# A change to a kernel

A Trainium2 kernel in Tile. Each change is traced through the code before it is run; then its result is given, and at the end why.

## The inputs

From the reference program:

~~~python
D_MODEL = 1024
BATCH = 1
SEQ = 1024
DEPTH = 1
CTX_LEN = 256
GRID_W = 64
EPS = 1e-6
N_MOD = 6
MLA_HEADS = 8
Q_LORA = 256
KV_LORA = 128
QK_NOPE = 128
QK_ROPE = 64
V_DIM = 128
ROPE_THETA = 10000.0
ATTN_SCALE = (QK_NOPE + QK_ROPE) ** -0.5
Q_BLOCK = 128
D_INNER = 2 * D_MODEL
SSD_HEADDIM = 64
SSD_HEADS = D_INNER // SSD_HEADDIM
SSD_GROUPS = 4
HEADS_PER_GROUP = SSD_HEADS // SSD_GROUPS
D_STATE = 128
CONV_W = 5
CONV_DIM = D_INNER + 2 * SSD_GROUPS * D_STATE
CHUNK = 128
D_FF = -(-8 * D_MODEL // (3 * 256)) * 256
IN_SIZES = (Q_LORA, KV_LORA, QK_ROPE, D_INNER, CONV_DIM, 2 * SSD_HEADS, 2 * D_MODEL)
D_IN_PROJ = sum(IN_SIZES)
kernel_name = "hybrid_mla_ssd_dit_layer"
_first_inputs = setup_inputs
_narrow_inputs = setup_inputs
~~~

The reference program's inputs, by name, type and shape:

~~~text
x: float32 [1, 1024, 1024]
c: float32 [1, 1024]
ctx: float32 [1, 256, 1024]
c_ctx: float32 [1024]
w_ada: float32 [1, 1024, 6144]
b_ada: float32 [1, 6144]
w_norm_mix: float32 [1, 1024]
w_in: float32 [1, 1024, 7680]
w_q_norm: float32 [1, 256]
w_uq: float32 [1, 256, 1536]
w_kv_norm: float32 [1, 128]
w_ukv: float32 [1, 128, 2048]
conv_w: float32 [1, 5, 3072]
conv_b: float32 [1, 3072]
dt_bias: float32 [1, 2, 32]
a_log: float32 [1, 2, 32]
d_skip: float32 [1, 32]
w_ssd_norm: float32 [1, 2048]
w_o_mla: float32 [1, 1024, 1024]
w_o_ssd: float32 [1, 2048, 1024]
w_out: float32 [1, 1024, 1024]
w_norm_ffn: float32 [1, 1024]
w_ffn_in: float32 [1, 1024, 5632]
w_ffn_down: float32 [1, 2816, 1024]
w_norm_final: float32 [1024]
~~~

## The kernel

This version passes the check below. Parts that the changes do not touch are left out, as marked.

~~~python
import math
from contextlib import ExitStack
import numpy as np
import concourse.bass as bass
import concourse.tile as tile
from concourse import mybir
from concourse._compat import with_exitstack
F32 = mybir.dt.float32
F32R = mybir.dt.float32r
BF16 = mybir.dt.bfloat16
AF = mybir.ActivationFunctionType
ALU = mybir.AluOpType
AX = mybir.AxisListType
PSUM = bass.MemoryType.PSUM
DRAM = bass.MemoryType.DRAM
P = 128
D = 1024
T = 1024
TCX = 256
NT = T // P
NC = NT + TCX // P
TA = T + TCX
KD = D // P
EPS = 1e-6
GRID_W = 64
H = 8
ROPE = 64
ATTN_SCALE = (128 + 64) ** -0.5
DIN = 2048
G = 4
R = 8
HD = 64
NST = 128
FF = 2816
NFF = FF // P
THETA = 10000.0
C_WMIX, C_WFFN, C_WFIN, C_WQN, C_WKVN = 0, 8, 16, 24, 26
C_CONVW, C_CONVB, C_WSSD, C_BADA, C_C, C_DSK = 27, 147, 171, 187, 235, 251
C_N = 267
K_ID, K_ONE, K_SEL2, K_UP, K_LO, K_CK, K_SK, K_CS = 0, 128, 256, 258, 386, 514, 770, 1026
K_N = 1026 + 2048
R_X, R_B = 0, 512
RA_N = 640
R_BT, R_CT, R_XD, R_SZ = 0, 128, 256, 768
RB_N = 1280
NU, NW, NE = 80, 20, 4
ZG_A, ZG_B, ZG_C, ZG_D, ZG_E = 0, 2, 5, 6, 0
@with_exitstack
def hybrid_layer(ctx, tc, ins, out):
    nc = tc.nc
    V, S, GP, PE, SY = nc.vector, nc.scalar, nc.gpsimd, nc.tensor, nc.sync
    def pool(name, bufs=1, space=None, side=None, es=ctx):
        kw = {"reuse_waits": "tile"}
        if space is not None:
            kw["space"] = space
        if space == DRAM:
            kw = {"space": DRAM}
        if side is not None:
            kw["side"] = side
        return es.enter_context(tc.tile_pool(name=name, bufs=bufs, **kw))
    cp = pool("const")
    esW = ExitStack()
    wp = pool("w", side="right", es=esW)
    dr = pool("dram", space=DRAM)
    xT_d = dr.tile([KD, P, T], F32, name="xT_d")
    mq_d = [dr.tile([4, P, TA], F32, name=f"mq_d{s}") for s in "hl"]
    csT_d = dr.tile([NT, 64, P], F32, name="csT_d")
    ra_d = [dr.tile([NC, P, RA_N], F32, name=f"ra_d{g}") for g in range(G)]
    rb_d = [dr.tile([NT, P, RB_N], F32, name=f"rb_d{g}") for g in range(G)]
    sb_d = [[dr.tile([P, 512], F32, name=f"sb_d{g}_{c}") for c in range(NT)] for g in range(G)]
    sf_d = [dr.tile([P, 512], F32, name=f"sf_d{g}") for g in range(G)]
    gT_d = [dr.tile([P, T], F32, name=f"gT_d{k}") for k in range(16)]
    oT_d = [dr.tile([P, T], F32, name=f"oT_d{k}") for k in range(H)]
    x1_d = [dr.tile([P, T], F32, name=f"x1_d{k}") for k in range(KD)]
    bt_d = [[dr.tile([P, 512], F32, name=f"bt_d{i}_{j}") for j in range(NFF // 2)] for i in range(7)]
    y2_d = [dr.tile([4, P, T], F32, name=f"y2_d{k}") for k in range(G)]
    kc = cp.tile([P, K_UP], F32, name="kc")
    cols = cp.tile([P, C_N], F32, name="cols")
# ... lines 79 to 83 left out
    epsc = cp.tile([P, 1], F32, name="epsc")
    V.memset(epsc, EPS)
    modt = cp.tile([P, 6, KD, 2], F32, name="modt")
    a1 = cp.tile([P, KD, 2], F32, name="a1")
    a2 = cp.tile([P, KD], F32, name="a2")
    def wload(src, scale=None):
        n = src.shape[-1]
        raw = wp.tile([P, n], F32, tag="wr", name="wraw", bufs=2)
        hi = wp.tile([P, n], F32R, tag="wh", name="whi", bufs=4)
        lo = wp.tile([P, n], F32R, tag="wl", name="wlo", bufs=4)
        SY.dma_start(raw, src)
        if scale is not None:
            r3 = raw.rearrange("p (k c) -> p k c", c=P)
            GP.tensor_tensor(r3, r3, bc3(scale, P), ALU.mult)
        S.activation(hi, raw, AF.Copy)
        V.tensor_tensor(lo, raw, hi, ALU.subtract)
        return hi, lo
# ... lines 101 to 111 left out
    wpos = [0]
    def wnext(ahead=2):
        i = wpos[0]
        wpos[0] += 1
        while len(wtiles) < min(i + 1 + ahead, len(wseq)):
            n, j, sc = wseq[len(wtiles)]
            wtiles.append(wload(ins[n][j], sc))
        return wtiles[i]
    def mm3(ps, sh, sl, mh, ml, first, last, more=False):
        PE.matmul(ps, lhsT=sh, rhs=mh, start=first, stop=False, skip_group_check=more)
        PE.matmul(ps, lhsT=sh, rhs=ml, start=False, stop=False, skip_group_check=more)
        PE.matmul(ps, lhsT=sl, rhs=mh, start=False, stop=last, skip_group_check=more)
    def bc3(ap, n):
        return ap.unsqueeze(2).to_broadcast([ap.shape[0], ap.shape[1], n])
    def hs(hf):
        return slice(hf * 512, hf * 512 + 512)
    def ada_cols(j, hf, pa, pc):
        S.activation(rows, pa, AF.Copy)
        for q in range(4):
            PE.matmul(pc[:, 2 * q : 2 * q + 2], lhsT=rows[:, q * P : q * P + P], rhs=sel2, start=True, stop=True)
        o = C_BADA + 8 * j + 4 * hf
        V.tensor_tensor(modt[:, j, 4 * hf : 4 * hf + 4], pc[:, 0:8].rearrange("p (b v) -> p b v", v=2),
                        bc3(cols[:, o : o + 4], 2), ALU.add)
    def ada_steps(j, wtile, pa, pc):
        for k in range(KD):
            w = wtile(ins["w_ada"][j * KD + k])
            i = k % 4
            for hf in range(2):
                PE.matmul(pa[hf][32 * i : 32 * i + 32, :], lhsT=lc[:, k, :], rhs=w[:, hs(hf)],
                          start=k < 4, stop=k >= 4, tile_position=(0, 32 * i))
            if k < KD - 1:
                yield
        for hf in range(2):
            ada_cols(j, hf, pa[hf], pc)
        yield
    def steps(it, n):
        for _ in range(n):
            if next(it, 0) == 0:
                return
    esH = ExitStack()
    hp = pool("hT", side="right", es=esH)
    hT = [[hp.tile([P, T], F32R, name=f"hT{s}{k}") for k in range(KD)] for s in "hl"]
    esHc = ExitStack()
    hcp = pool("hcT", side="right", es=esHc)
    hcT = [[hcp.tile([P, TCX], F32R, name=f"hcT{s}{k}") for k in range(KD)] for s in "hl"]
    esD = ExitStack()
    dp = pool("dtp", es=esD)
    dt_t = dp.tile([P, NC, 64], F32, name="dt_t")
    cs_t = dp.tile([P, NC, 64], F32, name="cs_t")
    wst_t = dp.tile([P, NC, 64], F32, name="wst_t")
    dec_t = dp.tile([P, NC, 64], F32, name="dec_t")
    lc = dp.tile([P, KD, 32], F32, name="lc")
    rows = dp.tile([P, 512], F32, name="rows")
    msk = dp.tile([P, 2 * P], F32, name="msk")
# ... lines 166 to 171 left out
    cs_ = ap_.tile([P, 16], F32, name="cs_")
# ... lines 173 to 177 left out
    def wada(src):
        na[0] += 1
        w = wp.tile([P, 1024], F32, tag=("wh", "wl")[na[0] % 2], name="wada", bufs=4)
        SY.dma_start(w, src)
        return w
    def ada_in(j, ps, wtile):
        return ada_steps(j, wtile, [ps.tile([P, 512], F32, tag="pa", name="pa", bufs=2) for _ in range(2)],
                         ps.tile([P, 512], F32, tag="pc", name="pc", bufs=1))
    def xraw(t):
        xr = ap_.tile([P, D], F32, tag="xr", name="xr", bufs=6)
        SY.dma_start(xr, ins["ctx"][(t - NT) * P : (t - NT + 1) * P] if t >= NT else ins["x"][t * P : t * P + P])
        return xr
    def xkeep(xr, xs):
        for q in range(2):
            pt = psA.tile([P, 512], F32, tag="ptx", name="ptx", bufs=2)
            for b in range(4):
                k = q * 4 + b
                PE.transpose(pt[:, b * P : b * P + P], xr[:, k * P : k * P + P], ident)
            S.activation(xs[:, q * 4 : q * 4 + 4], pt.rearrange("p (b l) -> p b l", l=P), AF.Copy)
    def xstore(t, xs):
        SY.dma_start(xT_d[:, :, t * P : t * P + P].rearrange("k p l -> p k l"), xs)
    def xscale(xr):
        st = ap_.tile([P, 2], F32, tag="st", name="st", bufs=12)
        sq = ap_.tile([P, D], BF16, tag="xsq", name="xsq", bufs=1)
        S.activation(sq, xr, AF.Square, accum_out=st[:, 0:1])
        S.activation(st[:, 1:2], st[:, 0:1], AF.Sqrt, scale=1.0 / D, bias=epsc)
        V.reciprocal(st[:, 1:2], st[:, 1:2])
        V.tensor_scalar(xr, xr, st[:, 1:2], None, ALU.mult)
    def modulated(hf, xn):
        n = len(xn) * P
        v = 0 if hf < 2 else 1
        for k in range(KD):
            pt = psA.tile([P, 512], F32, tag="pt", name="pt", bufs=3)
            for i, x_ in enumerate(xn):
                PE.transpose(pt[:, i * P : i * P + P], x_[:, k * P : k * P + P], ident)
            hf32 = ap_.tile([P, 512], F32, tag="hf32", name="hf32", bufs=2)
# ... lines 214 to 228 left out
    for t in range(4):
        xs_t.append(xp.tile([P, KD, P], F32, name=f"xs{t}"))
# ... lines 231 to 241 left out
    ck = bp.tile([P, NT, 32], F32, name="ck")
    sk = bp.tile([P, NT, 32], F32, name="sk")
    dtb = bp.tile([P, 64], F32, name="dtb")
    nega = bp.tile([P, 64], F32, name="nega")
    dr_ = bp.tile([P, NC, 64], F32, name="dr_")
    w1 = bp.tile([P, NC, 64], F32, name="w1")
    def misc_tile(t):
        c0 = 0 if t < NT else 256
        n = 512 - c0
        pm = psB.tile([P, 512], F32, tag="pm", name="pm", bufs=2)
# ... lines 252 to 259 left out
        mt = bp.tile([P, 512], F32, tag="mt", name="mt", bufs=3)
        st = bp.tile([P, 2], F32, tag="stb", name="stb", bufs=3)
        junk = bp.tile([P, 256], F32, tag="junkb", name="junkb", bufs=1)
# ... lines 263 to 274 left out
        if t < NT:
            r4 = bp.tile([P, 4, 32], F32, tag="r4", name="r4", bufs=2)
# ... lines 277 to 288 left out
    def misc_out(t, mt):
        b0 = 0 if t < NT else 2
        pt = psB.tile([P, 4, P], F32, tag="pt", name="ptb", bufs=1)
        for b in range(b0, 4):
            PE.transpose(pt[:, b, :], mt[:, b * P : b * P + P], ident)
        of = bp.tile([P, 4, P], F32, tag="of", name="of", bufs=2)
        oh = bp.tile([P, 4, P], F32R, tag="oh", name="oh", bufs=2)
        ol = bp.tile([P, 4, P], F32R, tag="ol", name="ol", bufs=2)
# ... lines 297 to 319 left out
    def xprep(t):
        if t < NT:
            xs = ap_.tile([P, KD, P], F32, tag="xs", name="xs", bufs=1)
            xkeep(xn_t[t], xs)
            xstore(t, xs)
        xscale(xn_t[t])
    pend = [None]
    def misc(t):
        mt = misc_tile(t)
        if pend[0] is not None:
            misc_out(*pend[0])
        pend[0] = (t, mt)
# ... lines 332 to 350 left out
    UW = T + 4 + TCX + 4
    def proj_block(w, pps):
        wh, wl = w
        for k in range(KD):
            c = slice(k * P, k * P + P)
            for hf in range(2):
                mm3(pps[hf], wh[:, c], wl[:, c], hT[0][k][:, hs(hf)], hT[1][k][:, hs(hf)], k == 0, k == KD - 1)
    def xbc_mm(b):
        w = wnext()
        pps = [ps1.tile([P, 512], F32, tag="pp", name="pp", bufs=5) for _ in range(2)]
        proj_block(w, pps)
        if b < 20:
            ppc = ps1.tile([P, 512], F32, tag="pp", name="ppc", bufs=5)
            for k in range(KD):
                c = slice(k * P, k * P + P)
                mm3(ppc[:, 0:TCX], w[0][:, c], w[1][:, c], hcT[0][k], hcT[1][k], k == 0, k == KD - 1)
            pps.append(ppc)
        return pps
# ... lines 369 to 374 left out
    S.activation(u_, ax, AF.Exp, scale=-1.0)
# ... lines 376 to 383 left out
    pcf = psB.tile([P, NC, 32], F32, tag="pm", name="pcf", bufs=2)
    pcb = psB.tile([P, NC, 32], F32, tag="pm", name="pcb", bufs=2)
# ... lines 386 to 389 left out
    for q in range(2):
        ptt = psB.tile([P, 5, 64], F32, tag="pm", name="ptt", bufs=2)
# ... lines 392 to 397 left out
    for q in range(2):
        pct = psB.tile([64, 4, P], F32, tag="pt", name="pct", bufs=1)
        for i in range(4):
            PE.transpose(pct[:, i, :], cs_t[:, q * 4 + i, :], ident)
        cst = bp.tile([64, 4, P], F32, tag="cst", name="cst", bufs=1)
# ... lines 403 to 405 left out
    esB.close()
    def h8(t_, dirn, g, t):
        o = dirn * 32 + g * R
        return t_[:, t, o : o + R]
    def v8(ap):
        return ap.rearrange("p (h q) -> p h q", q=HD)
    def weighted(g, t, dirn, xap):
        xw = sc.tile([P, 512], F32, tag="xw", name="xw", bufs=2)
        GP.tensor_tensor(v8(xw), v8(xap), bc3(h8(wst_t, dirn, g, t), HD), ALU.mult)
        return xw
    def chunk_state(g, t, dirn, s_prev, pst):
        sn = (s1p if dirn else sc).tile([P, 512], F32, tag=f"s{dirn}", name="sn", bufs=2)
        if s_prev is None:
            V.tensor_copy(sn, pst)
        else:
            GP.tensor_tensor(v8(sn), v8(s_prev), bc3(h8(dec_t, dirn, g, t), HD), ALU.mult)
            V.tensor_tensor(sn, sn, pst, ALU.add)
        return sn
    def split_lo(tag, src, lo=None):
        hi = s1p.tile([P, src.shape[-1]], F32R, tag=tag, name=tag, bufs=2)
        if lo is None:
            lo = src.bitcast(F32R)
        S.activation(hi, src, AF.Copy)
        V.tensor_tensor(lo, src, hi, ALU.subtract)
        return hi, lo
    def reverse_scan(g, new_ps):
# ... lines 432 to 434 left out
        def fetch(i):
            t, dirn = seq[i]
            if t not in cache or i > 3:
                xb = s1p.tile([P, RA_N], F32, tag="xb", name="xb", bufs=2)
                SY.dma_start(xb, ra_d[g][t])
                cache[t] = xb[:, R_X : R_X + 512], split_lo("bh", xb[:, R_B : R_B + P])
            xap, b_ = cache[t]
            xl = s1p.tile([P, 512], F32R, tag="xl", name="xl", bufs=2)
            return b_ + split_lo("xh", weighted(g, t, dirn, xap), xl)
# ... lines 444 to 455 left out
    with ExitStack() as es:
        p1 = pool("pc1", es=es)
        ps1b = pool("psC1b", space=PSUM, es=es)
        def ps_pt():
            return ps1b.tile([P, 512], F32, tag="pt", name="ptc", bufs=3)
        def xbc_conv(b, pps):
            nn = UW - 4 if b < 20 else T
            u = p1.tile([P, UW], F32, tag="u", name="u", bufs=2)
# ... lines 464 to 470 left out
            sv = p1.tile([P, UW - 4], F32, tag="sv", name="sv", bufs=2)
            def cw(j):
                o = C_CONVW + b * 5 + j
                return cols[:, o : o + 1]
# ... lines 475 to 479 left out
        def xbc_out(b, sv):
            sv3 = sv[:, 0:T].rearrange("p (c l) -> p c l", l=P)
            def trans(f_off, g):
                xt = p1.tile([P, NC, P], F32, tag="xt", name="xt", bufs=1)
                for q in range(3):
                    tl = range(4 * q, min(4 * q + 4, NC))
                    n = len(tl)
                    pt = ps_pt()
                    for i, t in enumerate(tl):
                        o = t * P if t < NT else T + 4 + (t - NT) * P
                        PE.transpose(pt[:, i * P : i * P + P], sv[:, o : o + P], ident)
                    (V.tensor_copy if q == 1 else S.copy)(
                        xt[:, 4 * q : 4 * q + n, :], pt[:, 0 : n * P].rearrange("p (c l) -> p c l", l=P))
                SY.dma_start(ra_d[g][:, :, f_off : f_off + P].rearrange("c p f -> p c f"), xt)
            def rb_store(off, src):
                SY.dma_start(rb_d[g][:, :, off : off + P].rearrange("c p f -> p c f"), src)
            if b < 16:
                g, bb = b // 4, b % 4
                trans(R_X + bb * P, g)
                xd = p1.tile([P, NT, P], F32, tag="xd", name="xd", bufs=1)
# ... lines 500 to 509 left out
        def ada_load():
            j, hf = halves[0]
            ws = []
            for k in range(KD):
                w = p1.tile([P, 512], F32, tag="wa2", name="wa2", bufs=8)
                S.dma_start(w, ins["w_ada"][j * KD + k][:, hs(hf)])
                ws.append(w)
            return ws
        def ada_half(ws):
            j, hf = halves.pop(0)
            pa = ps1.tile([P, 512], F32, tag="pp", name="pa", bufs=5)
            for k in range(KD):
                i = k % 4
                PE.matmul(pa[32 * i : 32 * i + 32, :], lhsT=lc[:, k, :], rhs=ws[k], start=k < 4, stop=k >= 4,
                          tile_position=(0, 32 * i))
            ada_cols(j, hf, pa, ps_pt())
# ... lines 526 to 570 left out
        for i in range(4):
            steps(scan, 3)
            steps(zg_steps(lambda: ps1.tile([P, 512], F32, tag="pp", name="pp", bufs=5),
                           lambda: p1.tile([P, T], F32, tag="xd", name="zt1", bufs=1)), 100)
# ... lines 575 to 577 left out
    with ExitStack() as es:
        p2 = pool("pc2", es=es)
        ps2 = pool("psC2", space=PSUM, es=es)
        def zg_all():
            for _ in range(28):
                yield from zg_steps(lambda: ps2.tile([P, 512], F32, tag="pp", name="pp2", bufs=3),
                                    lambda: p2.tile([P, T], F32, tag="zt", name="zt", bufs=1))
        zg = zg_all()
        def ld(tag, src, shape, bufs=2):
            t_ = p2.tile(shape, F32, tag=tag, name=tag, bufs=bufs)
            SY.dma_start(t_, src)
            return t_
        def load_in(i):
            g, t = i // NT, i % NT
            return dict(
                bc=ld("bc", rb_d[g][t][:, 0:R_XD], [P, R_XD], 4),
                cf=ld("cf", csT_d[t, g * R : g * R + R, :].partition_broadcast(P), [P, R, P]),
                cb=ld("cb", csT_d[t, 32 + g * R : 32 + g * R + R, :].partition_broadcast(P), [P, R, P]))
        def load_out(i, c):
            g, t = i // NT, i % NT
            c["sb"] = ld("sbt", sb_d[g][t], [P, 512])
            c["ra"] = ld("ra", ra_d[g][t], [P, RA_N])
            c["xz"] = ld("xz", rb_d[g][t][:, R_XD:RB_N], [P, RB_N - R_XD])
        def in_a(i, c):
# ... lines 602 to 604 left out
            c["xm"] = [p2.tile([P, 4, P], F32, tag="xm", name="xm", bufs=6) for _ in range(2)]
# ... lines 606 to 609 left out
            pg = ps2.tile([P, P], F32, tag="pg", name="pg", bufs=1)
            PE.matmul(pg, lhsT=bT, rhs=cT, start=True, stop=True)
            gw = p2.tile([P, 2, P], F32, tag="gw", name="gw", bufs=3)
# ... lines 613 to 622 left out
            ef = p2.tile([P, 2, 2, 2, P], F32, tag="ef", name="ef", bufs=3)
# ... lines 624 to 629 left out
        def in_b(i, c):
# ... lines 631 to 633 left out
            for hh in range(2):
                um = p2.tile([P, 4, P], F32, tag="um", name="um", bufs=3)
# ... lines 636 to 642 left out
        def out_a(i, c, sf):
# ... lines 644 to 647 left out
            for hh in range(2):
                py = ps2.tile([P, 2, 2, P], F32, tag="py", name="py", bufs=2)
# ... lines 650 to 654 left out
            if t < NT - 1:
                pst = ps2.tile([P, 512], F32, tag="pst", name="pst", bufs=1)
# ... lines 657 to 662 left out
            pyd = ps2.tile([P, 4, P], F32, tag="pyd", name="pyd", bufs=1)
# ... lines 664 to 672 left out
        def out_b(i, c):
            yt = p2.tile([P, 2, 2, P], F32, tag="yt", name="yt", bufs=2)
            V.tensor_tensor(yt, c["ef"][:, :, 0], c["pyd"].rearrange("p (a j) l -> p a j l", j=2), ALU.add)
            GP.tensor_tensor(yt, yt, c["xz"][:, R_SZ - R_XD : RB_N - R_XD].rearrange("p (a j l) -> p a j l", j=2, l=P), ALU.mult)
            return yt.rearrange("p a j l -> p (a j) l")
        def chunk_end(i, yt):
            g, t = i // NT, i % NT
            SY.dma_start(y2_d[g][:, :, t * P : t * P + P].rearrange("j p l -> p j l"), yt)
# ... lines 681 to 690 left out
        for i in range(n):
            if i % NT == 0:
                sf = sc.tile([P, 512], F32, tag="s0", name="sf", bufs=2)
                SY.dma_start(sf, sf_d[i // NT])
            c = cs.pop(i)
            steps(zg, ZG_A)
            sf = out_a(i, c, sf)
# ... lines 698 to 708 left out
        steps(zg, 1000)
    esD.close()
    esH.close()
    with ExitStack() as es:
        pf = pool("pd0", es=es)
        p3 = pool("pd1", es=es)
        pe_ = pool("pd2", es=es)
        pv_ = pool("pd3", es=es)
        psD = pool("psD", space=PSUM, es=es)
        def load2(pl, j, n, name):
            r_ = []
            for s_ in range(2):
                t_ = pl[s_].tile([P, n], F32R, name=name + "hl"[s_])
                SY.dma_start(t_.bitcast(F32), mq_d[s_][j][:, 0:n])
                r_.append(t_)
            return r_
        ckv = load2((pf, pe_), 2, TA, "ckv")
        cq = [load2((pe_, pe_), b, T, f"cq{b}") for b in range(2)]
        cs4 = pe_.tile([P, T], F32, name="cs4")
        sn2 = pe_.tile([P, T], F32, name="sn2")
        SY.dma_start(cs4, ins["consts"][:, K_CS : K_CS + T])
        SY.dma_start(sn2, ins["consts"][:, K_CS + T : K_CS + 2 * T])
        krh, krl = load2((p3, p3), 3, TA, "kr")
        wk = wnext()
        wv = wnext(1)
        kk, qq, vv, uq, qrs = {}, {}, {}, {}, {}
        def head_q(h, hf):
# ... lines 736 to 739 left out
            qh, ql = [p3.tile([P, 512], F32R, tag=n_, name=n_, bufs=2) for n_ in ("qh", "ql")]
            pq = psD.tile([P, T], F32, tag="sA", name="pq", bufs=2)
# ... lines 742 to 748 left out
            if pair:
                pr_ = pq[:, 512:1024]
                rt = p3.tile([P, 512], F32, tag="rt", name="rt", bufs=1)
                rs = wp.tile([P, 512], F32, tag="wr", name="rs", bufs=2)
# ... lines 753 to 756 left out
                qr = p3.tile([P, 2, 512], F32R, tag="qr", name="qr", bufs=2)
# ... lines 758 to 764 left out
        def head_k(h):
            kh = p3.tile([P, TA], F32R, tag="kh", name="kh", bufs=2)
            kl = p3.tile([P, TA], F32R, tag="kl", name="kl", bufs=2)
            pk = psD.tile([P, T], F32, tag="sA", name="pk", bufs=2)
            pkc = psD.tile([P, TCX], F32, tag="sB", name="pkc", bufs=1)
# ... lines 770 to 778 left out
        def pair_v(hh):
            vh = pv_.tile([P, NC, 256], F32R, tag="vh", name="vh", bufs=1)
            vl = pv_.tile([P, NC, 256], F32R, tag="vl", name="vl", bufs=1)
            c = slice(hh * 256, hh * 256 + 256)
            for q in range(3):
                tl = range(4 * q, min(4 * q + 4, NC))
                n = len(tl)
                pv = psD.tile([P, 4, 256], F32, tag="sA", name="pv", bufs=2)
# ... lines 787 to 793 left out
        def scores(h, qt, res):
# ... lines 795 to 797 left out
            sA = psD.tile([P, T], F32, tag="sA", name="sA", bufs=2)
            sB = psD.tile([P, TCX], F32, tag="sB", name="sB", bufs=1)
            mx = p3.tile([P, 8], F32, tag="mx", name="mx", bufs=4)
            for dst, ks in ((sB, slice(1024, 1280)), (sA[:, 0:512], slice(0, 512)), (sA[:, 512:1024], slice(512, 1024))):
# ... lines 802 to 806 left out
                if dst is sB:
                    pr = p3.tile([P, TA], F32, tag="pr", name="prob", bufs=3)
# ... lines 809 to 819 left out
        def transp(pr, pth, ptl, i):
            for q in range(3):
                tl = range(4 * q, min(4 * q + 4, NC))
                n = len(tl)
                pt = psD.tile([P, 4, P], F32, tag="tp", name="ptp", bufs=2)
                for a, t in enumerate(tl):
                    PE.transpose(pt[:, a, :], pr[:, t * P : t * P + P], ident)
                dh, dl = pth[:, 4 * q : 4 * q + n, i * P : i * P + P], ptl[:, 4 * q : 4 * q + n, i * P : i * P + P]
                S.activation(dh, pt[:, 0:n, :], AF.Copy)
                V.tensor_tensor(dl, pt[:, 0:n, :], dh, ALU.subtract)
                yield
        def pvmul(h, qp, v, pth, ptl):
            vh, vl = v
            c = slice((h % 2) * P, (h % 2) * P + P)
            po = psD.tile([P, 256], F32, tag="po", name="po", bufs=1)
            for t in range(NC):
                mm3(po, vh[:, t, c], vl[:, t, c], pth[:, t, :], ptl[:, t, :], t == 0, t == NC - 1)
                if t % 2 == 1 and t < NC - 1:
                    yield
            ob = p3.tile([P, 256], F32, tag="ob", name="ob", bufs=2)
            S.activation(ob, po, AF.Copy)
            S.dma_start(oT_d[h][:, qp * 256 : qp * 256 + 256], ob)
# ... lines 842 to 850 left out
        for i in range(n):
            h, qp = i // 4, i % 4
            h1, q1 = (i + 1) // 4, (i + 1) % 4
            pth = pv_.tile([P, NC, 256], F32R, tag="pth", name="pth", bufs=2)
            ptl = pv_.tile([P, NC, 256], F32R, tag="ptl", name="ptl", bufs=2)
# ... lines 856 to 867 left out
            if h + 1 < H:
# ... lines 869 to 872 left out
                if qp == 2:
                    head_q(h + 1, 1)
                if qp == 3 and h % 2 == 1:
                    steps(pv, 9)
                    pair_v((h + 1) // 2)
        steps(pv, 9)
    with ExitStack() as es:
        p4 = pool("pe", es=es)
        psE = pool("psE", space=PSUM, es=es)
        def u(name, dt=F32):
            return p4.tile([P, 512], dt, tag="u", name=name, bufs=NU)
        def ps():
            return psE.tile([P, 512], F32, tag="ps", name="pse", bufs=8)
        def split(src, new=u):
            hi, lo = new("hi", F32R), new("lo", F32R)
            S.activation(hi, src, AF.Copy)
            V.tensor_tensor(lo, src, hi, ALU.subtract)
            return hi, lo
        def load_half(src, hf, sums=None, fast=False):
            hi, lr = u("hi", F32R), u("lo", F32R)
            lo = lr.bitcast(F32)
            SY.dma_start(lo, src[:, hs(hf)])
            if sums is not None:
                sq_add(sums, hf, lo)
            if fast:
                V.tensor_copy(hi, lo)
            else:
                S.activation(hi, lo, AF.Copy)
            V.tensor_tensor(lr, lo, hi, ALU.subtract)
            return hi, lr
        def load_y2(k, hf):
            return load_half(y2_d[k // 4][k % 4], hf, ssy, k < 8 and k % 2 == 0)
        def sq_add(sums, hf, src, eng=None):
            if sums[hf] is None:
                sums[hf] = u("sqa")
                S.activation(sums[hf], src, AF.Square)
            else:
                sq = u("sq")
                S.activation(sq, src, AF.Square)
                (eng or GP).tensor_tensor(sums[hf], sums[hf], sq, ALU.add)
        def half(w, srcs, hf):
            pp = ps()
            n = len(srcs)
            for k in range(n):
                c = slice(k * P, k * P + P)
                mm3(pp, w[0][:, c], w[1][:, c], *srcs[k][hf], k == 0, k == n - 1)
            return pp
        def rstd_cols(src, n):
            pc = ps()
            for t in range(4):
                PE.matmul(pc[:, t : t + 1], lhsT=src[:, t * P : t * P + P], rhs=ones[:, 0:1], start=True, stop=True)
            rf = p4.tile([P, 4], F32, tag="rf", name="rf", bufs=4)
            S.activation(rf, pc[:, 0:4], AF.Sqrt, scale=1.0 / n, bias=epsc)
            V.reciprocal(rf, rf)
            return rf
        def to_rows(rf):
            pb = ps()
            for t in range(4):
                PE.matmul(pb[:, t * P : t * P + P], lhsT=rf[:, t : t + 1].to_broadcast([P, P]), rhs=ident,
                          start=True, stop=True)
            r_ = u("rst")
            S.activation(r_, pb, AF.Copy)
            return r_
        def ld(name, src, new=u):
            t_ = new(name)
            SY.dma_start(t_, src)
            return t_
        def gate(k):
            return [ld("gt", gT_d[k][:, hs(hf)]) for hf in range(2)]
        ssy = [None, None]
        acc = [[None, None] for _ in range(KD)]
        y2 = [[load_y2(k, 0)] for k in range(8)]
        for k in range(8):
            y2[k].append(load_y2(k, 1))
        y2b = []
        for d in range(KD):
            w = wnext()
            for hf in range(2):
                acc[d][hf] = u("acc")
                S.activation(acc[d][hf], half(w, y2, hf), AF.Copy)
                if d >= 4:
                    continue
                y2b.append([load_y2(8 + 2 * d + hf, 0)])
        for k in range(8):
            y2b[k].append(load_y2(8 + k, 1))
        oT = []
        gts = []
        def gated(d, hf, rss):
            gt = gts[d][hf]
            GP.tensor_tensor(gt, gt, rss, ALU.mult)
            GP.tensor_tensor(acc[d][hf], acc[d][hf], gt, ALU.mult)
        for d in range(KD):
            w = wnext()
            gts.append(gate(8 + d))
            for hf in range(2):
                V.tensor_tensor(acc[d][hf], acc[d][hf], half(w, y2b, hf), ALU.add)
# ... lines 969 to 975 left out
            if d >= 2:
                for hf in range(2):
                    gated(d, hf, rss[hf])
            oT.append([load_half(oT_d[d], 0)])
        for d in range(KD):
            oT[d].append(load_half(oT_d[d], 1))
        mg = []
        for d in range(KD):
            w = wnext()
            gt = gate(d)
            mg.append([])
            for hf in range(2):
                V.tensor_tensor(gt[hf], gt[hf], half(w, oT, hf), ALU.mult)
                V.tensor_tensor(gt[hf], gt[hf], acc[d][hf], ALU.add)
                mg[d].append(split(gt[hf]))
        sqa = [None, None]
        bx = [{} for _ in range(4)]
        bop = {}
        def out_block(hf, d):
            w = wnext()
            xr = ld("x1", xT_d[d][:, hs(hf)])
            V.scalar_tensor_tensor(xr, half(w, mg, hf), modt[:, 2, d, 0:1], xr, ALU.mult, ALU.add)
            sq_add(sqa, hf, xr, V if hf and d > 3 else GP)
            SY.dma_start(x1_d[d][:, hs(hf)], xr)
            return xr
        def h2_block(hf, d, x_, r_):
            h_ = u("h2")
            V.scalar_tensor_tensor(h_, x_, a2[:, d : d + 1], r_, ALU.mult, ALU.mult)
            S.activation(h_, h_, AF.Identity, bias=modt[:, 3, d, 0:1])
            bx[d % 4][(11 if d < 4 else 21) + hf] = h_
        xs_ = [out_block(0, d) for d in range(KD)]
        xt_ = []
        for d in range(KD):
            xt_.append(out_block(1, d))
            if d == 0:
                rc = rstd_cols(sqa[0], D)
            if d == 1:
                r1 = to_rows(rc)
            if d >= 2:
                h2_block(0, d - 2, xs_[d - 2], r1)
                bop[1 + (d - 2) // 4, (d - 2) % 4] = split(bx[(d - 2) % 4][11 if d < 6 else 21])
        for d in (6, 7):
            h2_block(0, d, xs_[d], r1)
            bop[2, d % 4] = split(bx[d % 4][21])
        esW.close()
        pw = pool("pw", side="right", es=es)
        def uw(name, dt=F32):
            return pw.tile([P, 512], dt, tag="uw", name=name, bufs=NW)
        def a_prep(i, q, get):
            if i == 7:
                V.tensor_tensor(q[21], q[11], q[21], ALU.subtract)
            elif i == 6:
                V.tensor_tensor(q[21], get(22), q[21], ALU.subtract)
            r_ = split(get({1: 11, 2: 12, 7: 21, 6: 21, 4: 22, 5: 11, 3: 12}[i]), uw)
            if i == 6:
                V.tensor_tensor(q[11], q[21], q[11], ALU.add)
                V.tensor_tensor(q[12], q[12], q[21], ALU.subtract)
            return r_
        A_NEW = {1: 11, 2: 12, 7: 21, 6: 22}
        A_ORDER = (1, 7, 6, 2, 5, 4, 3)
        def run(steps_, ahead, loads):
            at = [0, 0]
            for n_, (_, _, mm, post) in enumerate(steps_):
                for w, most in ((0, loads), (1, ahead)):
                    while at[w] < min(n_ + 1 + most, len(steps_)):
                        steps_[at[w]][w]()
                        at[w] += 1
                mm()
                post()
        acts = {}
        def act_sums(j):
            a11, a12 = acts.pop(j)
            a21, a22 = acts.pop(j + NFF // 2)
            t2, t1, t4 = u("t2"), u("t1"), u("t4")
            GP.tensor_tensor(a12, a22, a12, ALU.subtract)
            GP.tensor_tensor(t2, a12, a11, ALU.add)
            GP.tensor_tensor(t1, a22, t2, ALU.subtract)
            GP.tensor_tensor(t4, a21, t2, ALU.subtract)
            for i, t_ in ((1, a11), (2, a21), (7, a12), (6, t2), (4, t4), (5, t1), (3, a22)):
                SY.dma_start(bt_d[i - 1][j], t_)
        def ffn_pair(f):
            q, st, held = {}, {}, {}
            def get(k):
                if k not in q:
                    b_, o = (f if k < 20 else NFF + f), (0 if k in (11, 21) else 512)
                    q[k] = ld("wr", ins["w_ffn"][b_][:, o : o + 512])
                return q[k]
            def load(i):
                if i in A_NEW:
                    get(A_NEW[i])
            def prep(i):
                for i_ in A_ORDER[: A_ORDER.index(i) + 1] if i in (7, 6, 5, 3) else (i,):
                    if i_ not in held:
                        if i_ == 7:
                            get(21)
                        if i_ == 6:
                            get(12)
                        held[i_] = a_prep(i_, q, get)
            def mm(i):
                b = st["b", i] = ps() if i not in (2, 3) else st["b", {2: 1, 3: 5}[i]]
                ah, al = held[i]
                for k in range(4):
                    c = slice(k * P, k * P + P)
                    mm3(b, ah[:, c], al[:, c], *bop[i, k], k == 0 and i not in (2, 3), k == 3, i in (2, 3))
            def post(i):
                b = st["b", i]
                if i == 1:
                    st[1] = u("p1")
                    S.activation(st[1], b, AF.Copy)
                elif i == 2:
                    st[0] = u("sg")
                    S.activation(st[0], b, AF.Silu)
                elif i == 6:
                    V.tensor_tensor(st[1], st[1], b, ALU.add)
                    st[7] = u("u3")
                    V.tensor_tensor(st[7], st[1], st["b", 7], ALU.add)
                elif i == 4:
                    c = u("c21")
                    V.tensor_tensor(c, st[7], b, ALU.add)
                    GP.tensor_tensor(st[0], c, st[0], ALU.mult)
                elif i == 5:
                    st[5] = u("c22")
                    V.tensor_tensor(st[5], st[7], b, ALU.add)
                elif i == 3:
                    c = st[1]
                    V.tensor_tensor(c, c, b, ALU.add)
                    S.activation(c, c, AF.Silu)
                    GP.tensor_tensor(c, c, st[5], ALU.mult)
                    acts[f] = (st[0], c)
                    if f >= NFF // 2:
                        act_sums(f - NFF // 2)
            return {i: [(lambda f_=f_, i=i: f_(i)) for f_ in (load, prep, mm, post)] for i in range(1, 8)}
        pairs = [ffn_pair(f) for j in range(NFF // 2) for f in (j, j + NFF // 2)]
        ffn = [p_[i] for i in (1, 2, 7, 6, 4, 5, 3) for p_ in pairs[:NE]]
        ffn += [p_[i] for p_ in pairs[NE:] for i in (1, 7, 2, 6, 5, 4, 3)]
        def h2_rest():
            r_ = to_rows(rstd_cols(sqa[1], D))
            for d in range(KD):
                h2_block(1, d, xt_[d], r_)
                j = d % 4
                if d > 3:
                    q = bx[j]
                    V.tensor_tensor(q[12], q[22], q[12], ALU.subtract)
                    bop[7, j] = split(q[12])
            for j in range(4):
                q = bx[j]
                V.tensor_tensor(q[12], q[12], q[11], ALU.add)
                bop[6, j] = split(q[12])
            for i, k in ((4, 21), (5, 11), (3, 22)):
                for j in range(4):
                    q = bx[j]
                    if i != 3:
                        V.tensor_tensor(q[k], q[21] if i == 4 else q[22], q[12], ALU.subtract)
                    bop[i, j] = split(q[k])
        first = ffn[0][2]
        ffn[0][2] = lambda: (h2_rest(), first())
# ... lines 1132 to 1134 left out
        FINAL = {2: (0, 0), 4: (4, 0), 5: (4, 1), 3: (0, 1)}
        def fin_half(hf):
            rc = rstd_cols(sqf[hf], D)
            for t in range(4):
                for q in range(2):
                    pt = ps()
                    for i in range(4):
                        PE.transpose(pt[:, i * P : i * P + P], x1[q * 4 + i, hf][:, t * P : t * P + P], ident)
                    ot = u("ot")
                    if q == 0:
                        V.scalar_tensor_tensor(ot, pt, rc[:, t : t + 1], wfb[0], ALU.mult, ALU.mult)
                    else:
                        S.activation(ot, pt, AF.Copy, scale=rc[:, t : t + 1])
                        (GP if t % 2 == 0 else V).tensor_tensor(ot, ot, wfb[1], ALU.mult)
                    r0 = (hf * 4 + t) * P
                    SY.dma_start(out[r0 : r0 + P, q * 512 : q * 512 + 512], ot)
        def down():
            nj = NFF // 2
# ... lines 1153 to 1156 left out
            def geta(j):
                def get(k):
                    if k not in qa[j]:
                        t_ = j + (nj if k in (12, 22) else 0)
                        c = slice(512, 1024) if k > 20 else slice(0, 512)
                        qa[j][k] = ld("wr", ins["w_down"][t_][:, c])
                    return qa[j][k]
                return get
            def load(i, j):
                if i in A_NEW:
                    geta(j)(A_NEW[i])
                tb[i, j] = ld("tb", bt_d[i - 1][j])
                if i in FINAL and j < 4:
                    d, hf = FINAL[i][0] + j, FINAL[i][1]
                    x1[d, hf] = ld("x1", x1_d[d][:, hs(hf)])
                if i == 6 and j < 2:
                    wfb.append(ld("wfb", ins["w_norm_final"][j * 512 : j * 512 + 512].partition_broadcast(P)))
            def prep(i, j):
                held[i, j] = a_prep(i, qa[j], geta(j)) + split(tb.pop((i, j)), uw)
            def mm(i, j):
                if j == 0:
                    held[i] = [ps() for _ in range(4)]
                if i == 3 and j < nj - 4:
                    rows_ = [(p, j) for p in range(4)]
                elif i == 3 and j < nj - 1:
                    rows_ = []
                elif i == 3:
                    rows_ = [(p, j_) for p in range(4) for j_ in range(nj - 4, nj)]
                else:
                    rows_ = [(p, j) for p in range(4)]
                for p, j_ in rows_:
                    c = slice(p * P, p * P + P)
                    ah, al, bh, bl = held[i, j_]
                    mm3(held[i][p], ah[:, c], al[:, c], bh, bl, j_ == 0, j_ == nj - 1)
            def done(d, hf, c):
                x_ = x1[d, hf]
                V.scalar_tensor_tensor(x_, c, modt[:, 5, d, 0:1], x_, ALU.mult, ALU.add)
                sq_add(sqf, hf, x_, V)
            def post(i, j):
                if j < nj - 1:
                    return
                for p in range(4):
                    s, b = st[p], held[i][p]
                    if i == 1:
                        s[1] = u("p1")
                        S.activation(s[1], b, AF.Copy)
                    elif i == 2:
                        c = u("c11")
                        V.tensor_tensor(c, s[1], b, ALU.add)
                        done(p, 0, c)
                    elif i == 7:
                        s[7] = u("p7")
                        S.activation(s[7], b, AF.Copy)
                    elif i == 6:
                        V.tensor_tensor(s[1], s[1], b, ALU.add)
                        V.tensor_tensor(s[7], s[1], s[7], ALU.add)
                    elif i == 4:
                        c = u("c21")
                        V.tensor_tensor(c, s[7], b, ALU.add)
                        done(p + 4, 0, c)
                    elif i == 5:
                        V.tensor_tensor(s[7], s[7], b, ALU.add)
                        done(p + 4, 1, s[7])
                        V.tensor_tensor(s[1], s[1], b, ALU.add)
                    else:
                        V.tensor_tensor(s[1], s[1], b, ALU.add)
                        done(p, 1, s[1])
                if i == 4:
                    fin_half(0)
                if i == 3:
                    fin_half(1)
            return [[(lambda f_=f_, i=i, j=j: f_(i, j)) for f_ in (load, prep, mm, post)]
                    for i in (1, 2, 7, 6, 4, 5, 3) for j in range(nj)]
        run(ffn + down(), 3, 7)
def _consts():
    k = np.zeros((P, K_N), np.float32)
    i = np.arange(P)
    k[:, K_ID : K_ID + P] = np.eye(P)
    k[:, K_UP : K_UP + P] = i[:, None] <= i[None, :]
    k[:, K_LO : K_LO + P] = i[:, None] >= i[None, :]
    k[:, K_ONE : K_ONE + P] = 1.0
    k[:, K_SEL2] = i % 32 == 0
    k[:, K_SEL2 + 1] = i % 32 == 1
    t = np.arange(T)
    nf = ROPE // 4
    freqs = np.power(np.float32(THETA), -(np.arange(nf, dtype=np.float32) / np.float32(nf)))
    ang = np.concatenate([(t // GRID_W).astype(np.float32)[:, None] * freqs,
                          (t % GRID_W).astype(np.float32)[:, None] * freqs], axis=-1)
    cos, sin = np.cos(ang), np.sin(ang)
    k[:, K_CK : K_CK + 256] = cos.reshape(NT, P, 32).transpose(1, 0, 2).reshape(P, 256)
    k[:, K_SK : K_SK + 256] = sin.reshape(NT, P, 32).transpose(1, 0, 2).reshape(P, 256)
    k[:, K_CS : K_CS + T] = np.concatenate([cos.T] * 4, axis=0)
    k[:, K_CS + T : K_CS + 2 * T] = np.concatenate([sin.T, sin.T, -sin.T, -sin.T], axis=0)
    return k
def _layout(a):
    w_in = a["w_in"][0]
    def blk(w):
        kk, n = w.shape
        return w.reshape(kk // P, P, n // P, P).transpose(2, 1, 0, 3).reshape(n // P, P, kk)
    def col(v):
        return v.reshape(-1, P).T
    def tiles4(w):
        return w.reshape(-1, P, w.shape[1])
# ... lines 1260 to 1287 left out
def kernel(**inputs):
# ... lines 1289 to 1293 left out
    for name, a in arrays.items():
        ins[name] = nc.dram_tensor(name, a.shape, mybir.dt.from_np(a.dtype), kind="ExternalInput").ap()
    out = nc.dram_tensor("out", (T, D), F32, kind="ExternalOutput").ap()
# ... lines 1297 to 1301 left out
~~~

## The check

Each version is built for the chip and then run in the instruction-level simulator with its race detector on. The run must end, and the outputs must be finite and agree with the reference within bounds. A version can fail by a data race, a semaphore race, a deadlock, NaN or inf, wrong values, a read of memory that it has not written, or a refusal by the build. The simulator fills memory that was never written with NaN and refuses most reads of bytes that still belong to an earlier tile. Tile gives a tile its slot at its first write; tiles of one tag take their slots in the order in which the code first writes them, while other ready work may be reordered; a deadlock over slots is found when the kernel is built.

## Change 1, to the kernel above

~~~diff
--- before.py
+++ after.py
@@ -712,8 +712,8 @@
     with ExitStack() as es:
         pf = pool("pd0", es=es)
         p3 = pool("pd1", es=es)
-        pe_ = pool("pd2", es=es)
-        pv_ = pool("pd3", es=es)
+        pv_ = pool("pd2", es=es)
+        pe_ = pool("pd3", es=es)
         psD = pool("psD", space=PSUM, es=es)
         def load2(pl, j, n, name):
             r_ = []
@@ -888,10 +888,13 @@
             S.activation(hi, src, AF.Copy)
             V.tensor_tensor(lo, src, hi, ALU.subtract)
             return hi, lo
-        def load_half(src, hf, sums=None, fast=False):
-            hi, lr = u("hi", F32R), u("lo", F32R)
-            lo = lr.bitcast(F32)
-            SY.dma_start(lo, src[:, hs(hf)])
+        def fetch(src, hf):
+            lr = u("lo", F32R)
+            SY.dma_start(lr.bitcast(F32), src[:, hs(hf)])
+            return lr
+        def load_half(src, hf, sums=None, fast=False, lr=None):
+            lr = lr if lr is not None else fetch(src, hf)
+            hi, lo = u("hi", F32R), lr.bitcast(F32)
             if sums is not None:
                 sq_add(sums, hf, lo)
             if fast:
@@ -900,8 +903,10 @@
                 S.activation(hi, lo, AF.Copy)
             V.tensor_tensor(lr, lo, hi, ALU.subtract)
             return hi, lr
-        def load_y2(k, hf):
-            return load_half(y2_d[k // 4][k % 4], hf, ssy, k < 8 and k % 2 == 0)
+        def y2_src(k):
+            return y2_d[k // 4][k % 4]
+        def load_y2(k, hf, lr=None):
+            return load_half(y2_src(k), hf, ssy, k < 8 and k % 2 == 0, lr)
         def sq_add(sums, hf, src, eng=None):
             if sums[hf] is None:
                 sums[hf] = u("sqa")
@@ -941,9 +946,10 @@
             return [ld("gt", gT_d[k][:, hs(hf)]) for hf in range(2)]
         ssy = [None, None]
         acc = [[None, None] for _ in range(KD)]
-        y2 = [[load_y2(k, 0)] for k in range(8)]
+        raw = [fetch(y2_src(k), hf) for hf in range(2) for k in range(8)]
+        y2 = [[load_y2(k, 0, raw[k])] for k in range(8)]
         for k in range(8):
-            y2[k].append(load_y2(k, 1))
+            y2[k].append(load_y2(k, 1, raw[8 + k]))
         y2b = []
         for d in range(KD):
             w = wnext()
@@ -996,31 +1002,16 @@
             xr = ld("x1", xT_d[d][:, hs(hf)])
             V.scalar_tensor_tensor(xr, half(w, mg, hf), modt[:, 2, d, 0:1], xr, ALU.mult, ALU.add)
             sq_add(sqa, hf, xr, V if hf and d > 3 else GP)
-            SY.dma_start(x1_d[d][:, hs(hf)], xr)
+            S.dma_start(x1_d[d][:, hs(hf)], xr)
             return xr
         def h2_block(hf, d, x_, r_):
             h_ = u("h2")
             V.scalar_tensor_tensor(h_, x_, a2[:, d : d + 1], r_, ALU.mult, ALU.mult)
             S.activation(h_, h_, AF.Identity, bias=modt[:, 3, d, 0:1])
             bx[d % 4][(11 if d < 4 else 21) + hf] = h_
-        xs_ = [out_block(0, d) for d in range(KD)]
-        xt_ = []
-        for d in range(KD):
-            xt_.append(out_block(1, d))
-            if d == 0:
-                rc = rstd_cols(sqa[0], D)
-            if d == 1:
-                r1 = to_rows(rc)
-            if d >= 2:
-                h2_block(0, d - 2, xs_[d - 2], r1)
-                bop[1 + (d - 2) // 4, (d - 2) % 4] = split(bx[(d - 2) % 4][11 if d < 6 else 21])
-        for d in (6, 7):
-            h2_block(0, d, xs_[d], r1)
-            bop[2, d % 4] = split(bx[d % 4][21])
-        esW.close()
-        pw = pool("pw", side="right", es=es)
+        pws = []
         def uw(name, dt=F32):
-            return pw.tile([P, 512], dt, tag="uw", name=name, bufs=NW)
+            return pws[0].tile([P, 512], dt, tag="uw", name=name, bufs=NW)
         def a_prep(i, q, get):
             if i == 7:
                 V.tensor_tensor(q[21], q[11], q[21], ALU.subtract)
@@ -1033,15 +1024,24 @@
             return r_
         A_NEW = {1: 11, 2: 12, 7: 21, 6: 22}
         A_ORDER = (1, 7, 6, 2, 5, 4, 3)
-        def run(steps_, ahead, loads):
-            at = [0, 0]
+        at = [0, 0]
+        def fill(steps_, w, n_):
+            while at[w] < min(n_, len(steps_)):
+                steps_[at[w]][w]()
+                at[w] += 1
+        def run(steps_, ahead, loads, pieces):
             for n_, (_, _, mm, post) in enumerate(steps_):
-                for w, most in ((0, loads), (1, ahead)):
-                    while at[w] < min(n_ + 1 + most, len(steps_)):
-                        steps_[at[w]][w]()
-                        at[w] += 1
+                fill(steps_, 0, n_ + 1 + loads)
+                fill(steps_, 1, n_ + 1 + ahead)
                 mm()
                 post()
+                if pieces:
+                    pieces.pop(0)()
+                for st_ in [x for x in late if x[0] <= n_]:
+                    st_[1]()
+                    late.remove(st_)
+                now[0] = n_
+        late, now = [], [0]
         acts = {}
         def act_sums(j):
             a11, a12 = acts.pop(j)
@@ -1051,8 +1051,10 @@
             GP.tensor_tensor(t2, a12, a11, ALU.add)
             GP.tensor_tensor(t1, a22, t2, ALU.subtract)
             GP.tensor_tensor(t4, a21, t2, ALU.subtract)
-            for i, t_ in ((1, a11), (2, a21), (7, a12), (6, t2), (4, t4), (5, t1), (3, a22)):
-                SY.dma_start(bt_d[i - 1][j], t_)
+            def store():
+                for i, t_ in ((1, a11), (2, a21), (7, a12), (6, t2), (4, t4), (5, t1), (3, a22)):
+                    SY.dma_start(bt_d[i - 1][j], t_)
+            late.append((now[0] + 6, store))
         def ffn_pair(f):
             q, st, held = {}, {}, {}
             def get(k):
@@ -1108,27 +1110,6 @@
         pairs = [ffn_pair(f) for j in range(NFF // 2) for f in (j, j + NFF // 2)]
         ffn = [p_[i] for i in (1, 2, 7, 6, 4, 5, 3) for p_ in pairs[:NE]]
         ffn += [p_[i] for p_ in pairs[NE:] for i in (1, 7, 2, 6, 5, 4, 3)]
-        def h2_rest():
-            r_ = to_rows(rstd_cols(sqa[1], D))
-            for d in range(KD):
-                h2_block(1, d, xt_[d], r_)
-                j = d % 4
-                if d > 3:
-                    q = bx[j]
-                    V.tensor_tensor(q[12], q[22], q[12], ALU.subtract)
-                    bop[7, j] = split(q[12])
-            for j in range(4):
-                q = bx[j]
-                V.tensor_tensor(q[12], q[12], q[11], ALU.add)
-                bop[6, j] = split(q[12])
-            for i, k in ((4, 21), (5, 11), (3, 22)):
-                for j in range(4):
-                    q = bx[j]
-                    if i != 3:
-                        V.tensor_tensor(q[k], q[21] if i == 4 else q[22], q[12], ALU.subtract)
-                    bop[i, j] = split(q[k])
-        first = ffn[0][2]
-        ffn[0][2] = lambda: (h2_rest(), first())
         x1 = {}
         wfb = []
         sqf = [None, None]
@@ -1193,6 +1174,8 @@
                 V.scalar_tensor_tensor(x_, c, modt[:, 5, d, 0:1], x_, ALU.mult, ALU.add)
                 sq_add(sqf, hf, x_, V)
             def post(i, j):
+                if i == 5 and j == 3:
+                    fin_half(0)
                 if j < nj - 1:
                     return
                 for p in range(4):
@@ -1221,13 +1204,54 @@
                     else:
                         V.tensor_tensor(s[1], s[1], b, ALU.add)
                         done(p, 1, s[1])
-                if i == 4:
-                    fin_half(0)
                 if i == 3:
                     fin_half(1)
             return [[(lambda f_=f_, i=i, j=j: f_(i, j)) for f_ in (load, prep, mm, post)]
                     for i in (1, 2, 7, 6, 4, 5, 3) for j in range(nj)]
-        run(ffn + down(), 3, 7)
+        allsteps = ffn + down()
+        xs_ = [out_block(0, d) for d in range(KD)]
+        xt_ = []
+        for d in range(KD):
+            xt_.append(out_block(1, d))
+            if d == 0:
+                rc = rstd_cols(sqa[0], D)
+            if d == 1:
+                r1 = to_rows(rc)
+            if d >= 2:
+                h2_block(0, d - 2, xs_[d - 2], r1)
+                bop[1 + (d - 2) // 4, (d - 2) % 4] = split(bx[(d - 2) % 4][11 if d < 6 else 21])
+            if d >= 4:
+                fill(allsteps, 0, d - 3)
+        esW.close()
+        pws.append(pool("pw", side="right", es=es))
+        fill(allsteps, 1, 2)
+        for d in (6, 7):
+            h2_block(0, d, xs_[d], r1)
+            bop[2, d % 4] = split(bx[d % 4][21])
+        r2 = []
+        def second(j):
+            for d in (j, j + 4):
+                h2_block(1, d, xt_[d], r2[1])
+            q = bx[j]
+            V.tensor_tensor(q[12], q[22], q[12], ALU.subtract)
+            bop[7, j] = split(q[12])
+        def t2_(j):
+            q = bx[j]
+            V.tensor_tensor(q[12], q[12], q[11], ALU.add)
+            bop[6, j] = split(q[12])
+        def t4_(j):
+            q = bx[j]
+            V.tensor_tensor(q[21], q[21], q[12], ALU.subtract)
+            bop[4, j] = split(q[21])
+        def t1_(j):
+            q = bx[j]
+            V.tensor_tensor(q[11], q[22], q[12], ALU.subtract)
+            bop[5, j] = split(q[11])
+        def b22_(j):
+            bop[3, j] = split(bx[j][22])
+        pieces = [lambda: r2.append(rstd_cols(sqa[1], D)), lambda: r2.append(to_rows(r2[0]))]
+        pieces += [(lambda f_=f_, j=j: f_(j)) for f_ in (second, t2_, t4_, t1_, b22_) for j in range(4)]
+        run(allsteps, 3, 7, pieces)
 def _consts():
     k = np.zeros((P, K_N), np.float32)
     i = np.arange(P)
~~~

### Trace

1. The diff, hunk by hunk.
 - Pools `pv_` and `pe_` swap opening order; names swap too.
 - `load_half` is split into `fetch` (a DMA into a "u" slot) and the rest; sixteen raw y2 tiles are fetched first.
 - The `x1_d` store moves to the S queue.
 - `pw` becomes `pws[0]`, filled later.
 - `run` gains `pieces`, `late` and `now`; `fill` is factored out.
 - `act_sums` no longer stores `bt_d` at once; it queues `store` in `late`.
 - `h2_rest` is removed and becomes pieces.
 - `fin_half(0)` moves from the end of i == 4 to `post(5, 3)`.
 - `out_block` runs after `allsteps` is built, with early fills.

2. Pools. `pf, p3, pv_, pe_` all live in one ExitStack and close together. Sizes are unchanged, so the sum is unchanged. `ckv` uses `pf` and `pe_`, `cq` uses `pe_`; these are opened before use. Closed.

3. Fetch. Is `lr` written before it is read? `raw = [fetch(y2_src(k), hf) for hf in range(2) for k in range(8)]` puts hf 0 at indices 0..7 and hf 1 at 8..15, which matches `raw[k]` and `raw[8 + k]`. The other callers pass no `lr`, and `fetch` then allocates it. Live "u" slots: 16 raw, 16 hi, two sums and passing squares, under NU = 80. Closed by those indices.

4. `pws`. Does any `uw` call precede the append? During `out_block`, only `fill(allsteps, 0, d - 3)` runs, which means loads for d = 4..7, at[0] from 1 to 4. Loads call `get`, hence `ld` with `u`. `fill(allsteps, 1, 2)` follows `pws.append`. `out_block` draws weights through `wnext` before `esW.close()`. Closed.

5. Pieces against their consumers. One piece runs after each step's `post`. Step 0: `rstd_cols`; 1: `to_rows`; 2..5: `second`; 6..9: `t2_`; 10..13: `t4_`; 14..17: `t1_`; 18..21: `b22_`. The first NE = 4 pairs run i = 1 at steps 0..3, i = 2 at 4..7, i = 7 at 8..11, i = 6 at 12..15, i = 4 at 16..19, i = 5 at 20..23 and i = 3 at 24..27. So `bop[7]` is complete by 5 for step 8, `bop[6]` by 9 for 12, `bop[4]` by 13 for 16, `bop[5]` by 17 for 20, `bop[3]` by 21 for 24. `bop[1]` and `bop[2]` exist before `run`. In value: 12 becomes 22 − 12, then plus 11; 21 and 11 are then derived from that final 12, as in `h2_rest`. Closed.

6. PSUM. The pieces' `pc` and `pb` sit among the b tiles, but their readers (the Sqrt, the Copy to "rst") stand right behind. Eight slots: four b from i = 1 are released by the Silu at steps 4..7, then four of i = 7 are taken. No cycle shows.

7. "u" slots while stores are deferred. Does a later first write need a slot that only a later-coded store frees? `bop` holds 7·4·2 = 56. `act_sums(0)` runs in step 25 and `act_sums(1)` in step 27, holding 7 tiles each: 56 + 14 = 70. Weights for the following pairs add at most about 6 and p1, sg add 2, giving 78 before the first store at the end of step 30. During steps 8..14 the sum is about 73 (step 10: 34 `bop`, 15 `bx`, 8 p1/sg, at most 16 weights). A steady pair gives 56 + 7 + 6 + 5 = 74. All fit below 80, narrowly.

8. Deferred stores against the loads of `bt_d`. When is the last store emitted relative to the first load of the same tile? NFF = 2816 / 128 = 22, nj = 11. `ffn` has 22·7 = 154 steps, indices 0..153. `pairs` ends with f = 10 and f = 21, and the last list is `(1, 7, 2, 6, 5, 4, 3)`, so index 153 is i = 3 of f = 21. Its `post` calls `act_sums(10)`.

 `now[0] = n_` is the last line of an iteration, so within step 153 `now[0]` is 152. `late.append((now[0] + 6, store))` thus records 158. `[x for x in late if x[0] <= n_]` first takes it at the end of iteration 158.

9. The loads. `down()` appends steps `for i in (1, 2, 7, 6, 4, 5, 3) for j in range(nj)`, so i = 1, j = 10 is index 154 + 10 = 164. `fill(steps_, 0, n_ + 1 + loads)` with loads = 7 runs indices below n_ + 8. At n_ = 157 that bound is 165, so index 164 is loaded at the start of iteration 157. That load does `tb[i, j] = ld("tb", bt_d[i - 1][j])`, reading `bt_d[0][10]`.

 The store to `bt_d[0][10]` is created at the end of iteration 158, one full iteration later in code order. No other printed line writes `bt_d[0][10]`.

10. Does the dependency tracking rescue it? Tile tracks read-after-write through access history in traced order; a read traced before the write gets at most a write-after-read edge, putting the store after the load. So the DMA reads a DRAM tile with no earlier writer.

 Neighbours: `act_sums(9)` runs in step 139 with now 138, due 144; its load, index 163, runs at 156. That is fine. For j = 10 the i = 2 load is index 175, at n_ = 168, after 158. Only `bt_d[0][10]` is affected.

 Earlier code emitted the stores inside step 153's `post`, four iterations before the load at 157; the +6 delay exceeds that distance.

11. `fin_half(0)` at `post(5, 3)`: `x1[d, 0]` for d = 0..3 was finished by `done(p, 0, c)` at i = 2, and d = 4..7 by `done(p + 4, 0, c)` at i = 4, j = 10. Both precede step (5, 3). `wfb` is loaded at i = 6. Its `ps` tiles have four free banks beside `held[5]`, and the i = 4 banks were read in `post(4, 10)`. Closed. Lines 1153 to 1156 of `down` are left out; the load and the step order are printed.

12. The x1 store on S: `x1_d` is loaded in `down`, traced later, so it is ordered by the tile dependency. Closed.

13. Weighing. The only definite fault is step 9: the load of `bt_d[0][10]` at iteration 157 stands before its store at the end of 158, on every schedule. The read meets DRAM that was never written. NaN spreading to the output would be only a later effect, and a build refusal is less likely. The forecast is a read of unwritten memory.

Verdict before the run: it reads memory that it has not written, or goes out of bounds (chance of passing: 4 in 100).

### Result

The version produced NaN or inf.

~~~text
NonfiniteError: bt_d0_10_153 has 65536 nan elements, 100%
~~~

## Trying a fix

Steps 8 and 9 found it: `bt_d0_10_153` names `bt_d[0][10]`, and 65536 is its whole 128 by 512. Its store must be coded before iteration 157 loads it. With `now[0]` at 152, the delay may be at most 4, not 6.

~~~diff
--- before.py
+++ after.py
@@ -1055,5 +1055,5 @@
                 for i, t_ in ((1, a11), (2, a21), (7, a12), (6, t2), (4, t4), (5, t1), (3, a22)):
                     SY.dma_start(bt_d[i - 1][j], t_)
-            late.append((now[0] + 6, store))
+            late.append((now[0] + 4, store))
         def ffn_pair(f):
             q, st, held = {}, {}, {}
~~~

The last `store` falls due at 156 and is coded at the end of that iteration, before the load at the start of 157, so Tile orders the read after the write. All earlier stores are also two iterations sooner, which shortens the hold on "u" slots and adds no tile. The remaining risk is a second fault hidden by the NaN, perhaps in the moved pieces or `fin_half(0)`; a recount of their order shows none, so passing is likely. Chance of passing: 88 in 100.

The patched version passed the check.

The pass confirms that a delay of 4 puts the last `store` ahead of its load in traced order, and that no second fault shows in the simulator; the patched version was not run on a chip. The patch cures the fault by moving the write before the read. It gives up two iterations of deferral for every `act_sums` store, though only the last one needed it. The moved pieces were not tested alone.

## Why change 1 failed

Tile's dependency tracking follows the order in which the code traces accesses, so a store traced after a load cannot be that load's producer. Before the change, `act_sums` stored at once inside its own step, which kept every write ahead of the prefetch. On a chip the load would fetch whatever that DRAM held, giving wrong values; not run.

The trace in hindsight. Steps 8 to 10 decided it, and their step indices recount correctly, as does step 5's piece schedule. One slip, in step 9: the store at the end of 158 is "one full iteration later"; the load opens iteration 157, so the compute of both 157 and 158 lies between. Step 13 and the verdict had the mechanism right but the reported outcome wrong: they expected a refused read of unwritten memory and put NaN down as a later effect, while the checker reported NaN in the tile itself. That the failing version ran to this point settles the build doubts over slots and pools; the pass of the patched version settles the early `fin_half(0)` in the simulator. Step 7's "at most about 6" weights is an estimate, and step 11 rests partly on the left-out lines of `down`.

To carry over. When stores through DRAM are deferred by a number of steps while loads are prefetched, compare, for each tile, the iteration that emits the store with the one that emits the first load of that tile, counting when the step counter is updated; here the last producer had the smallest margin.
